# A change to a kernel

A Trainium2 kernel in raw Bass. Each change is traced through the code before it is run; then its result is given, and at the end why.

## The inputs

From the reference program:

~~~python
D_MODEL = 1024
BATCH = 1
SEQ = 512
DEPTH = 2
GRID_W = 64
CTX_LEN = 256
N_MIXERS = 2
N_HEADS = 16
HEAD_DIM = D_MODEL // N_HEADS
NA_KH = 8
NA_KW = 16
SWA_KV_HEADS = 4
SWA_GROUP = N_HEADS // SWA_KV_HEADS
SWA_WINDOW = 128
SWA_BLOCK = 128
D_FF = 4 * D_MODEL
ROPE_BASE = 10000.0
NORM_EPS = 1e-6
NEG_INF = -1e30
N_NA_LAYERS = (DEPTH + 1) // 2
N_SWA_LAYERS = DEPTH // 2
EPS = 1e-6
DA_HEADS = 8
DA_QK_DIM = 64
DA_V_DIM = 2 * DA_QK_DIM
DA_WIDTH = DA_HEADS * DA_V_DIM
Q_BLOCK = 128
ML_HEADS = 4
ML_QK_DIM = 128
ML_V_DIM = 256
ML_WIDTH = ML_HEADS * ML_V_DIM
ML_CHUNK = 128
CONV_WIDTH = 4
SG_GROUPS = 8
SG_CHUNK = 128
SG_WIDTH = 2 * D_MODEL
SG_GROUP_DIM = SG_WIDTH // SG_GROUPS
EVEN_SIZES = (
    DA_HEADS * 2 * DA_QK_DIM,
    DA_HEADS * 2 * DA_QK_DIM,
    DA_WIDTH,
    DA_WIDTH,
    2 * ML_HEADS * ML_QK_DIM,
    ML_WIDTH,
    ML_HEADS,
    ML_HEADS,
    ML_WIDTH,
    ML_WIDTH,
)
EVEN_IN = sum(EVEN_SIZES)
ODD_SIZES = (SG_WIDTH, SG_WIDTH, SG_WIDTH)
def setup_inputs(seed=0):
    out = dict(first_inputs(seed))
    for name, value in second_inputs(seed + 1).items():
        if name != "x":
            out[name + "_2"] = value
    return out
def setup_inputs(seed=0):
    import zlib
    import numpy as np
    out = dict(_drawn_inputs(seed))
    spreads = {}
    factors = {'g_mix': 8.0,
     'g_mlp': 2.837,
     'na_q_gain': 8.0,
     'na_k_gain': 8.0,
     'na_rpb': 8.0,
     'swa_q_gain': 8.0,
     'swa_k_gain': 8.0,
     'swa_sink': 8.0,
     'l0_b_igate_2': 64.0,
     'l0_conv_b_2': 28.59,
     'l0_lambda_q1_2': 18.622,
     'l0_lambda_k1_2': 3.608,
     'l0_lambda_q2_2': 3.496,
     'l0_lambda_k2_2': 200.0,
     'l1_sg_norm_g_2': 29.44,
     'l0_pre_g_2': 3.869,
     'l0_b_fgate_2': 3.567,
     'l0_da_head_g_2': 8.0,
     'l0_ml_head_g_2': 8.0,
     'l0_post_g_2': 6.79,
     'l1_pre_g_2': 4.105,
     'l1_b_spatial_2': 7.535,
     'l1_post_g_2': 7.058}
    for name, (base, spread) in spreads.items():
        noise = np.random.default_rng([zlib.crc32(name.encode()), seed]).standard_normal(out[name].shape)
        drawn = base * np.exp(spread * noise) if base else spread * noise
        out[name] = __import__('jax').numpy.asarray(drawn.astype(out[name].dtype))
    for name, factor in factors.items():
        out[name] = (out[name] * factor).astype(out[name].dtype)
    return out
~~~

## The kernel

This version passes the check below. Parts that the changes do not touch are left out, as marked.

~~~python
from contextlib import ExitStack
import numpy as np
import concourse.bass as bass
from concourse import mybir
ALU = mybir.AluOpType
ACT = mybir.ActivationFunctionType
F32 = mybir.dt.float32
F32R = mybir.dt.float32r
AX_X = mybir.AxisListType.X
P = 128
DM = 1024
KT = DM // P
LAT = 512
CTX = 256
TOK = LAT + CTX
# ... lines 16 to 23 left out
GRID_H, LOC = 8, 256
# ... lines 25 to 51 left out
class Steps:
    def __init__(self, sem):
        self.sem, self.base = sem, CREDIT
    def plan(self, before=(), body=(), rounds=0, after=()):
# ... lines 56 to 60 left out
    def at(self, name, i=None, back=0):
        before, body, after = self.parts
        if name in before:
            return self.base + before.index(name) + 1
        if name in after:
            return self.base + len(before) + len(body) * self.rounds + after.index(name) + 1
        const = self.base + len(before) + body.index(name) + 1 - back * len(body)
        return i * len(body) + const
    def so_far(self, i=None):
        before, body, _ = self.parts
# ... lines 71 to 83 left out
        before, body, _ = self.parts
        assert self.next == len(before) + len(body)
        self.next = len(before)
    def close(self):
        assert self.next == sum(map(len, self.parts)), (self.next, [x[-1:] for x in self.parts])
# ... lines 89 to 110 left out
def allocate(nc, ctx):
# ... lines 112 to 116 left out
    m.sem = sem
# ... lines 118 to 130 left out
    m.bank = ctx.enter_context(nc.psum_tensor("bank", [P, 8, 512], F32))
# ... lines 132 to 135 left out
    m.A, m.D, m.G, m.E = (Steps(sem(x)) for x in
                          ("scalar_steps", "vector_steps", "gpsimd_steps", "tensor_steps"))
# ... lines 138 to 184 left out
        ins = eng.tensor_tensor(m.wl[:, s, w], m.raw[:, s, w], m.wh[:, s, w].bitcast(F32), ALU.subtract)
# ... lines 186 to 242 left out
class Stats:
# ... lines 244 to 262 left out
    def sum(self, pe, outs):
        pe.wait_ge(*self.added(5))
        for x, part in enumerate((self.acc, self.sq[0], self.sq[1])):
            if x:
                pe.wait_ge(*self.squared(5 + x))
            for out, cut in outs:
                ins = pe.matmul(out, cst(self.m, "ones"), cut(part), start=(x == 0), stop=(x == 2))
        ins.then_inc(self.m.st_summed.sem)
# ... lines 271 to 342 left out
        ins = eng.tensor_tensor(m.wl[:, s, w], m.raw[:, s, w], m.wh[:, s, w].bitcast(F32), ALU.subtract)
# ... lines 344 to 563 left out
        m, at = self.m, self.step
# ... lines 565 to 598 left out
def mlp_stage(nc, m, layer, tok, rstd, first, second):
# ... lines 600 to 602 left out
    with ExitStack() as ctx:
# ... lines 604 to 642 left out
        with nc.Block() as block:
# ... lines 644 to 737 left out
            def _(pe):
# ... lines 739 to 807 left out
                after.sum(pe, [(m.lin[1][:, a:b], (lambda t, a=a, b=b: t[:, a:b]) if layer == 0 else (lambda t: t))
# ... lines 809 to 908 left out
class Attention:
    def __init__(self, sb, m, units, s_sb, sink=None, kn="kn", v_step="e_v"):
        self.m, self.units, self.s_sb, self.sink, self.kn, self.v_step = m, units, s_sb, sink, kn, v_step
# ... lines 912 to 919 left out
        for u in range(n):
# ... lines 921 to 927 left out
            e += [f"pt{u}"]
            self.order.append((f"pt{u}", (u + 1) % 2, "A"))
# ... lines 930 to 936 left out
    def near(self, u):
        return self.units[u]["near"]
    def max_names(self, u):
        return ([f"add{u}", f"ml{u}"] if self.near(u) else []) + [f"mc{u}", f"m{u}"] + (
            [f"mn{u}"] if self.sink is not None else [])
    def exp_names(self, u):
        return ([f"xa{u}"] if self.near(u) else []) + ([f"xs{u}"] if self.sink is not None else []) + [f"x{u}"]
    def norm_names(self, u):
        return ([f"sum{u}"] if self.near(u) else []) + [f"r{u}", f"n{u}"]
# ... lines 946 to 949 left out
    def soft(self, act, i, u):
        m, A, st = self.m, self.m.A, self.stat[:, u, :]
        act.wait_ge(m.D.sem, m.D.at(("mn" if self.sink is not None else "m") + str(u), i))
        act.wait_ge(*self.two_back(m.E, "pt", u, i))
        own(act, A, i)
        if self.near(u):
            w = self.near(u)[1] - self.near(u)[0]
# ... lines 957 to 962 left out
    def act(self, act, i, banks, pt_copies, y_rows, yh, y_tok, between):
        m, A = self.m, self.m.A
        self.soft(act, i, 0)
        for u in range(self.n):
            if u + 1 < self.n:
                self.soft(act, i, u + 1)
            act.wait_ge(m.E.sem, m.E.at(f"pt{u}", i))
            own(act, A, i)
            for dst, src in pt_copies(u, m.lin[banks.buffer(f"pt{u}")]):
# ... lines 972 to 975 left out
            if u % self.per == self.per - 1:
# ... lines 977 to 980 left out
                act.activation(yh(hd), m.lin[banks.buffer(f"y{hd}")][rows_, 0:y_tok], ACT.Copy).then_inc(
                    *A.mark(f"yh{hd}"))
    def maximum(self, dve, i, u, mask, ready):
        m, D = self.m, self.m.D
        bank, st = m.lin[2 + u % 2], self.stat[:, u, :]
# ... lines 986 to 988 left out
        near = self.near(u)
        if near:
            w = near[1] - near[0]
# ... lines 992 to 1005 left out
        elif near:
# ... lines 1007 to 1010 left out
    def normalise(self, dve, i, u):
# ... lines 1012 to 1014 left out
        w = self.near(u)[1] - self.near(u)[0] if self.near(u) else 0
        if w:
            if self.sink is not None:
                dve.tensor_scalar(st[:, 4:5], st[:, 4:5], st[:, 3:4], st[:, 6:7], ALU.add,
                                  ALU.add).then_inc(*D.mark(f"sum{u}"))
            else:
                dve.tensor_tensor(st[:, 4:5], st[:, 3:4], st[:, 4:5], ALU.add).then_inc(*D.mark(f"sum{u}"))
# ... lines 1022 to 1026 left out
    def dve(self, dve, i, banks, mask, ready, y_rows, yh, yl, y_tok):
# ... lines 1028 to 1030 left out
        for u in range(self.n):
# ... lines 1032 to 1034 left out
            if u % self.per == self.per - 1:
# ... lines 1036 to 1038 left out
                dve.tensor_tensor(yl(hd), m.lin[banks.buffer(f"y{hd}")][y_rows(hd), 0:y_tok],
                                  yh(hd).bitcast(F32), ALU.subtract).then_inc(*D.mark(f"e_y{hd}"))
    def scores(self, pe, i, u, query, keys):
# ... lines 1042 to 1045 left out
        bank, near = m.lin[2 + u % 2], self.near(u)
        if near:
            pe.matmul(bank[:, 0:near[1] - near[0]], query(u), keys(u, near[0], near[1]), start=True,
# ... lines 1049 to 1051 left out
    def pe(self, pe, i, banks, query, keys, weigh):
# ... lines 1053 to 1055 left out
        for u in range(self.n):
# ... lines 1057 to 1059 left out
            freed = banks.freed(f"pt{u}", i)
            if freed[0] is m.A.sem:
                pe.wait_ge(*freed)
            w = self.near(u)[1] - self.near(u)[0] if self.near(u) else 0
            cols = range(LAT - w, TOK, P)
            out = m.lin[banks.buffer(f"pt{u}")]
            for n, c in enumerate(cols):
                ins = pe.transpose(out[:, n * P:n * P + P], self.e[:, u % 2, c:c + P], cst(m, "ident"))
            ins.then_inc(*m.E.mark(f"pt{u}"))
            if u % self.per == self.per - 1:
                hd = u // self.per
                pe.wait_ge(m.A.sem, m.A.at(f"e_pt{u}", i))
                weigh(hd, m.lin[banks.buffer(f"y{hd}")]).then_inc(*m.E.mark(f"y{hd}"))
# ... lines 1073 to 1076 left out
        ins = dve.scalar_tensor_tensor(out=m.h[:, n, a:b], in0=m.lin[buffer][:, a:b],
                                       scalar=m.mod[:, layer, gate, n, w:w + 1], in1=m.h[:, n, a:b],
                                       op0=ALU.mult, op1=ALU.add)
    ins.then_inc(*m.D.mark(f"e_{name}"))
PER_UNIT = ("scored", "turned", "weighed", "maxed", "exped", "copied", "inverted", "normed")
class Count:
    def __init__(self, sem, base=0):
        self.sem, self.base = sem, base
    def at(self, n):
        return self.sem, self.base + n
class Linear:
    def __init__(self, m, banks, done, free):
        self.banks, self.done, self.free = [m.bank[:, b, :] for b in banks], done, free
        self.count = len(self.banks)
    def out(self, n):
        return self.banks[n % self.count]
# ... lines 1093 to 1111 left out
def na_stage(nc, m):
    A, D, E = m.A, m.D, m.E
    QK, NEAR = 3, 4
    with ExitStack() as ctx:
# ... lines 1116 to 1122 left out
        e = sb("e", [P, 2, LOC + CTX])
        pt = sb("pt", [P, 2, LOC + CTX])
        stat = sb("stat", [P, 2, 16])
        norm = Apply(m, m.rstd, TOK, lambda k, w: m.gsc[:, 0, 0, k, w:w + 1],
                     lambda k, w: m.mod[:, 0, 0, k, w:w + 1],
                     [pt[:, 0, :], pt[:, 1, :], s_sb[:, :, :].rearrange("p h n -> p (h n)")], by_columns=True)
        after = Stats(m, (qkn[:, 0, 0, :], qkn[:, 0, 1, :]), qkn[:, 1, 0, :], m.rstd[:, :])
        def count(name):
            return Count(m.sem("na_" + name))
# ... lines 1132 to 1136 left out
        scored, turned, weighed, maxed, exped, copied, inverted, normed = (m.shared(n) for n in PER_UNIT)
# ... lines 1138 to 1153 left out
        for n, at in ((3, (1, 3)), (4, (7,)), (5, (9,)), (6, (12,)), (7, (14,)), (8, (17,)), (9, (19,)), (10, (22,)),
                      (11, (24,)), (12, (27,)), (13, (29,)), (14, (32, 33)), (15, (35, 37))):
# ... lines 1156 to 1176 left out
        for u in range(PAIRS * (NEAR + 1)):
# ... lines 1178 to 1184 left out
            order += [("sum", chunk_at[u][1])] if u in chunk_at else []
        order += [("wo", 3, x) for x in range(12)]
        use = {x: n for n, x in enumerate(order)}
        landings = {f: 16 * (sum(2 if g[0] != "qk" else 1 for g in fills[fill[f] % 2:fill[f] + 1:2])) for f in fills}
# ... lines 1189 to 1194 left out
        def banks(G):
            return m.bank[:, 2 + 2 * (G % 3):4 + 2 * (G % 3), :]
# ... lines 1197 to 1210 left out
        with nc.Block() as block:
# ... lines 1212 to 1282 left out
            def _(act):
# ... lines 1284 to 1304 left out
                def values(j, p):
# ... lines 1306 to 1312 left out
                    elif p == 1:
# ... lines 1314 to 1319 left out
                def exps(G):
                    i, t = groups[G]
                    s, st = banks(G), stat[:, G % 2, :]
                    act.wait_ge(*maxed.at(G + 1))
                    if G:
                        act.wait_ge(*turned.at(G))
                    if t < NEAR:
# ... lines 1327 to 1329 left out
                        for hd in range(2):
                            ins = act.activation(e[:, hd, LOC:LOC + CTX], s[:, hd, LOC:LOC + CTX], ACT.Exp,
                                                 bias=st[:, 4 + hd:5 + hd], accum_out=st[:, 10 + hd:11 + hd])
                    else:
                        for hd in range(2):
                            for c in range(2):
                                q = 2 * hd + c
                                ins = act.activation(e[:, hd, c * CTX:c * CTX + CTX],
                                                     s[:, hd, c * CTX:c * CTX + CTX], ACT.Exp,
                                                     bias=st[:, 4 + q:5 + q], accum_out=st[:, 8 + q:9 + q])
                    ins.then_inc(exped.sem)
                def copy(G):
                    i, t = groups[G]
                    act.wait_ge(*turned.at(G + 1))
                    if G:
                        act.wait_ge(*weighed.at(G))
                    act.activation(pt[:, :, :], banks(G), ACT.Copy).then_inc(copied.sem)
                def high_y(G):
                    i, t = groups[G]
                    act.wait_ge(*weighed.at(G + 1))
                    if t < NEAR:
                        ins = act.activation(grid(yh[:, i % 4, 0:LAT])[:, :, 16 * t:16 * t + 16],
                                             columns_as_rows(banks(G)[:, 0, 0:P]), ACT.Copy)
                    else:
                        ins = act.activation(yh[:, i % 4, LAT:TOK], banks(G)[:, 0, 0:CTX], ACT.Copy)
# ... lines 1355 to 1406 left out
            def _(dve):
                def normalise_qk(i, p):
# ... lines 1409 to 1413 left out
                    else:
                        for x in range(2):
                            y, c = qk_part(i, p)[:, x, :], slice(x * CTX, x * CTX + CTX)
# ... lines 1417 to 1419 left out
                def maximum(G):
                    i, t = groups[G]
                    s, st = banks(G), stat[:, G % 2, :]
# ... lines 1423 to 1433 left out
                    dve.tensor_reduce(st[:, 2:4], s[:, :, LOC:LOC + CTX], AX_X, ALU.max, negate=True)
# ... lines 1435 to 1442 left out
                def normalise(G):
# ... lines 1444 to 1446 left out
                    if t < NEAR:
# ... lines 1448 to 1451 left out
                        for hd in range(2):
                            x = e[:, hd, local(t).start:LOC + CTX]
                            ins = dve.tensor_scalar(x, x, st[:, 12 + hd:13 + hd], None, ALU.mult)
                    else:
                        dve.reciprocal(st[:, 12:16], st[:, 8:12]).then_inc(inverted.sem)
                        dve.wait_ge(*inverted.at(G + 1))
                        for q in range(4):
                            x = e[:, q // 2, q % 2 * CTX:q % 2 * CTX + CTX]
                            ins = dve.tensor_scalar(x, x, st[:, 12 + q:13 + q], None, ALU.mult)
                    ins.then_inc(normed.sem)
                def low_y(G):
                    i, t = groups[G]
                    dve.wait_ge(*y_high.at(G + 1))
                    if t < NEAR:
                        hi, lo = (grid(y[:, i % 4, 0:LAT])[:, :, 16 * t:16 * t + 16] for y in (yh, yl))
                        o = columns_as_rows(banks(G)[:, 0, 0:P])
                    else:
                        hi, lo = (y[:, i % 4, LAT:TOK] for y in (yh, yl))
                        o = banks(G)[:, 0, 0:CTX]
                    dve.tensor_tensor(lo, o, hi.bitcast(F32), ALU.subtract).then_inc(set_free.sem)
                def gated(j, xs):
                    if j == 0:
                        dve.wait_ge(*lin.read(use["sum", 11]))
                    for y in xs:
# ... lines 1476 to 1483 left out
                        else:
                            for k in (2 * x, 2 * x + 1):
                                ins = dve.scalar_tensor_tensor(
                                    out=m.h[:, k, LAT:TOK], in0=lin.out(n)[:, k % 2 * CTX:k % 2 * CTX + CTX],
# ... lines 1488 to 1495 left out
                for G, (i, t) in enumerate(groups):
# ... lines 1497 to 1519 left out
                    if G in chunk_at:
                        c = chunk_at[G][1]
                        n = use["sum", c]
# ... lines 1523 to 1530 left out
            def _(pe):
# ... lines 1532 to 1548 left out
                def qk(i, p):
# ... lines 1550 to 1556 left out
                    for x in ((p,) if p < 2 else (0, 1)):
                        a, b = (0, LAT) if p < 2 else (LAT, TOK)
                        o = out if p < 2 else out[:, x * CTX:x * CTX + CTX]
# ... lines 1560 to 1584 left out
                def output(j, xs):
# ... lines 1586 to 1591 left out
                    for y in xs:
# ... lines 1593 to 1595 left out
                        for k in ((2 * x + u,) if u < 2 else (2 * x, 2 * x + 1)):
                            a, b = (0, LAT) if u < 2 else (LAT, TOK)
                            o = lin.out(n) if u < 2 else lin.out(n)[:, k % 2 * CTX:k % 2 * CTX + CTX]
# ... lines 1599 to 1604 left out
                def scores(G):
                    i, t = groups[G]
                    s = banks(G)
# ... lines 1608 to 1612 left out
                    if t < NEAR:
                        c = slice(t * P, t * P + P)
                        a, b = (GRID_H * x for x in NA_KEYS[t])
                        for o, keys in ((local(t), slice(a, b)), (slice(LOC, LOC + CTX), slice(LAT, TOK))):
# ... lines 1617 to 1619 left out
                    else:
                        for c in range(2):
                            for hd in range(2):
                                r = half(hd)
                                ins = pe.matmul(s[:, hd, c * CTX:c * CTX + CTX], q[r, LAT + c * P:LAT + c * P + P],
                                                k[r, LAT:TOK], start=True, stop=True)
                    ins.then_inc(scored.sem)
                def turn(G):
                    i, t = groups[G]
                    s = banks(G)
                    pe.wait_ge(*normed.at(G + 1))
                    for hd in range(2):
# ... lines 1632 to 1636 left out
                        else:
                            for b in range(2):
                                for c in range(2):
                                    o = (2 * b + c) * P
                                    ins = pe.transpose(s[:, hd, o:o + P],
                                                       e[:, hd, c * CTX + b * P:c * CTX + b * P + P], cst(m, "ident"))
                    ins.then_inc(turned.sem)
                def weigh(G):
                    i, t = groups[G]
                    s, vp = banks(G), v[:, i // 2 % 2, :, i % 2 * P:i % 2 * P + P]
# ... lines 1647 to 1650 left out
                    if t < NEAR:
                        blocks = [(tile, keys) for _, tile, keys in LOCAL[t]] + [(4, WHOLE), (5, WHOLE)]
                        for b, (tile, keys) in enumerate(blocks):
                            for hd in range(2):
                                r = half(hd)
                                ins = pe.matmul(s[r, 0, 0:P], vp[keys, tile, r], pt[keys, hd, b * P:b * P + P],
                                                start=(b == 0), stop=(b == 3))
                    else:
                        for b in range(2):
                            for hd in range(2):
                                r = half(hd)
                                ins = pe.matmul(s[r, 0, 0:CTX], vp[:, 4 + b, r], pt[:, hd, b * CTX:b * CTX + CTX],
                                                start=(b == 0), stop=(b == 1))
                    ins.then_inc(weighed.sem)
# ... lines 1665 to 1673 left out
                for G, (i, t) in enumerate(groups):
# ... lines 1675 to 1710 left out
                    if G in chunk_at:
                        c = chunk_at[G][1]
                        n = use["sum", c]
# ... lines 1714 to 1719 left out
                after.sum(pe, [(m.lin[1][:, a:b], lambda t, a=a, b=b: t[:, a:b]) for a, b, _ in spans(TOK)])
# ... lines 1721 to 1732 left out
def swa_stage(nc, m, rstd_u):
    A, D, E = m.A, m.D, m.E
    TILES, PRE = 4, N_ADA + 3 * PAIRS + 32
    with ExitStack() as ctx:
        sb = scratch(nc, ctx, m)
        v = sb("v", [P, 6, KV_HEADS * DH])
        kt = sb("k_rotated", [P, KV_HEADS, TOK])
        qt = sb("q_rotated", [P, 2, 2, LAT])
        yh, yl = sb("y_hi", [P, 4, LAT], F32R), sb("y_lo", [P, 4, LAT], F32R)
        x, sq = sb("x", [P, 2, LAT]), sb("sq", [P, 2, LAT])
        table, band = sb("cos_sin", [P, 2, LAT]), sb("band", [P, 3 * P])
        s_sb = sb("s", [P, 2, 3 * P + 1])
        e = sb("e", [P, 2, 3 * P + 1 + CTX])
        pt = sb("pt", [P, 3, LAT])
        stat = sb("stat", [P, 2, 16])
        norm = Apply(m, rstd_u, TOK, lambda k, w: m.gsc[:, 1, 0, k, w:w + 1],
                     lambda k, w: m.mod[:, 1, 0, k, w:w + 1], [pt[:, n, :] for n in range(3)] + [e[:, n, 0:LAT] for n in range(2)])
        after = late_stats(m)
        def count(name):
            return Count(m.sem("swa_" + name))
        chunk_in = [count("chunk_in0"), count("chunk_in1")]
        chunk_hi, chunk_lo = count("chunk_hi"), count("chunk_lo")
        tables_in = count("tables_in")
        lin_done, lin_free = count("lin_done"), [count("lin_free0"), count("lin_free1")]
# ... lines 1757 to 1762 stand in the diff
        A.plan()
        D.plan()
        E.plan()
        m.G.plan()
        fills = [("q", 0), ("kk", 0), ("vv", 0), ("q", 1), ("q", 2), ("wo", 0), ("q", 3), ("wo", 1), ("wo", 2), ("wo", 3)]
        fill = {f: n for n, f in enumerate(fills)}
        slot = dict(zip(fills, (0, 1, 0, 0, 0, 1, 0, 1, 0, 1)))
        earlier = {f: max((y for y in range(n) if slot[fills[y]] == slot[f]), default=None) for n, f in enumerate(fills)}
        split_at = {0: ("q", 1), 6: ("q", 2), 8: ("wo", 0), 13: ("q", 3), 17: ("wo", 1), 21: ("wo", 2), 25: ("wo", 3)}
        half_at = {6: ("kk", 1, 1, 2)}
        for u, f, p in ((0, ("kk", 1), 0), (2, ("q", 1), 0), (4, ("q", 1), 1), (8, ("q", 2), 0), (10, ("q", 2), 1),
                        (17, ("q", 3), 0), (19, ("q", 3), 1)):
            half_at.update({u: f + (p, 0), u + 1: f + (p, 1)})
        sums_at = {2: ("kk", 1, 0), 4: ("q", 1, 0), 6: ("q", 1, 1), 7: ("kk", 1, 1), 10: ("q", 2, 0), 12: ("q", 2, 1),
                   19: ("q", 3, 0), 21: ("q", 3, 1)}
        swaps_at = {u + 1: f for u, f in sums_at.items() if f != ("kk", 1, 1)}
        outputs_at = {12: (0, (0,)), 13: (0, (1,)), 14: (0, (2, 3)), 15: (0, (4, 5)), 16: (0, (6, 7)), 21: (1, (0, 1)),
                      22: (1, (2, 3)), 23: (1, (4, 5)), 24: (1, (6, 7)), 25: (2, (0,)), 26: (2, (1,)), 27: (2, (2,)),
# ... lines 1781 to 1786 stand in the diff
        rotated = {f: n for n, f in enumerate(f for f in ropes if f[0] == "q" or f[2] == 0)}
        order = [("q", 0, 0), ("q", 0, 1), ("kk", 0, 0), ("q", 0, 2), ("q", 0, 3), ("kk", 0, 1)]
        order += [("q", 0, 4), ("q", 0, 5), ("kk", 0, 2), ("kk", 0, 3), ("vv", 0, 0), ("kk", 0, 4)]
        order += [("vv", 0, 1), ("vv", 0, 2)]
        lane = {x: n % 2 for n, x in enumerate(order)}
        for u in range(PAIRS * TILES):
            if u in sums_at:
                kind, j, p = sums_at[u]
                order += [(kind, j, total_of[p])]
                lane[order[-1]] = item[kind, j, p] % 2
            if u in swaps_at:
                kind, j, p = swaps_at[u]
                order += [(kind, j, swap[p])]
                lane[order[-1]] = item[kind, j, p] % 2
            if u in half_at and half_at[u][3]:
                kind, j, p, _ = half_at[u]
                order += [(kind, j, proj[p])]
                lane[order[-1]] = item[kind, j, p] % 2
            for k in outputs_at.get(u, (0, ()))[1]:
                order += [("wo", outputs_at[u][0], k)]
                lane[order[-1]] = 1 - lane[order[-2]]
# ... lines 1808 to 1810 left out
        use = {x: n for n, x in enumerate(order)}
# ... lines 1812 to 1816 left out
        units = [(i, t) for i in range(PAIRS) for t in range(TILES)]
# ... lines 1818 to 1822 left out
        def width(f, p):
            return CTX if f[0] == "kk" and p else LAT
# ... lines 1825 to 1833 left out
        def banks(G):
            return m.bank[:, 2 + 3 * (G % 2):5 + 3 * (G % 2), :]
        def half(hd):
            return slice(DH * hd, DH * hd + DH)
        def near(t):
            a, b = max(0, t - 1) * P, min(4, t + 2) * P
            return a, b, b - a, a - (t - 1) * P
        def result(G):
            return banks(G)[:, 1 if near(units[G][1])[2] == CTX else 2, 0:P]
        def context_scores(s, t, hd):
            return s[:, hd, CTX:LAT] if near(t)[2] == CTX else s[:, 2, hd * CTX:hd * CTX + CTX]
        with nc.Block() as block:
            @block.sync
            def _(sp):
                def load(f):
# ... lines 1849 to 1853 left out
                    elif kind == "wo":
# ... lines 1855 to 1881 left out
            def _(act):
# ... lines 1883 to 1908 left out
                def values(p):
                    n = use["vv", 0, p]
                    act.wait_ge(*lin.ready(n))
                    act.wait_ge(*roped.at(2))
                    act.activation(v[:, 2 * p:2 * p + 2, :].rearrange("p t n -> p (t n)"), lin.out(n),
                                   ACT.Copy).then_inc(lin.free[lin.lane_of(n)].sem)
                def exps(G):
                    i, t = units[G]
                    s, st, w = banks(G), stat[:, G % 2, :], near(t)[2]
                    act.wait_ge(*maxed.at(G + 1))
                    if G:
                        act.wait_ge(*turned.at(G))
                    for hd in range(2):
                        act.activation(e[:, hd, 3 * P - w:3 * P + 1], s_sb[:, hd, 3 * P - w:3 * P + 1], ACT.Exp,
                                       bias=st[:, 4 + hd:5 + hd], accum_out=st[:, 8 + hd:9 + hd])
                    for hd in range(2):
                        ins = act.activation(e[:, hd, 3 * P + 1:3 * P + 1 + CTX], context_scores(s, t, hd), ACT.Exp,
                                             bias=st[:, 4 + hd:5 + hd], accum_out=st[:, 10 + hd:11 + hd])
                    ins.then_inc(exped.sem)
                def copy(G):
                    i, t = units[G]
                    s, w = banks(G), near(t)[2]
# ... lines 1931 to 1938 stand in the diff
                    ins.then_inc(copied.sem)
                def high_y(G):
                    i, t = units[G]
                    act.wait_ge(*weighed.at(G + 1))
                    act.activation(yh[:, i % 4, t * P:t * P + P], result(G), ACT.Copy).then_inc(y_high.sem)
                norm.act(act, 0, KT + 2)
                square(("q", 0), 0)
                square(("q", 0), 1)
                norm.act(act, KT + 2)
                square(("kk", 0), 0)
                rstd(("q", 0), 0)
                high(("vv", 0))
                square(("kk", 0), 1)
                rstd(("q", 0), 1)
                rstd(("kk", 0), 0)
                values(0)
                rstd(("kk", 0), 1)
                spread_keys(0)
                values(1)
                exps(0)
                values(2)
                for G, (i, t) in enumerate(units):
                    copy(G)
                    if G + 1 < len(units):
                        exps(G + 1)
                    if G in sums_at:
                        rstd(sums_at[G][0:2], sums_at[G][2])
                    if G in half_at and half_at[G][3] > 0:
                        square(half_at[G][0:2], half_at[G][2])
                    high_y(G)
                    if G in split_at:
                        high(split_at[G])
                    if G == 9:
                        spread_keys(1)
                act.wait_ge(*used(len(fills) - 2))
                split_hi(act, m, 0, 2, None)
                for k in range(KT):
                    act.wait_ge(*lin.read(use["wo", 3, k]))
                    after.square(act, k, quarters(m.h[:, k, 0:LAT]))
                act.wait_ge(*used(len(fills) - 1))
                split_hi(act, m, 1, 2, None)
# ... lines 1980 to 1985 stand in the diff
                def by_angle(f, p):
                    n, out, t = use[f + (swap[p],)], rotated_to(f, p), x_of(f, p)
                    dve.wait_ge(*lin.ready(n))
                    dve.tensor_tensor(out, lin.out(n), table[:, 1, :], ALU.mult).then_inc(lin.free[lin.lane_of(n)].sem)
                    dve.tensor_tensor(t, t, table[:, 0, :], ALU.mult).then_inc(by_cos.sem)
                def rotate(f, p):
                    n, out, r = use[f + (swap[p],)], rotated_to(f, p), rotated[f + (p,)]
                    dve.wait_ge(*lin.read(n))
                    dve.wait_ge(*by_cos.at(r + 1))
                    dve.tensor_tensor(out, out, x_of(f, p), ALU.add).then_inc(added.sem)
                    dve.wait_ge(*rstd_done.at(item[f + (p,)] + 1))
                    dve.wait_ge(*added.at(r + 1))
                    dve.tensor_tensor(out, out, sq_of(f, p), ALU.mult).then_inc(roped.sem)
                def context_keys(j):
                    f = ("kk", j)
                    dve.wait_ge(*rstd_done.at(item[f + (1,)] + 1))
                    dve.tensor_tensor(kt[:, 2 * j, LAT:TOK], x_of(f, 1), sq_of(f, 1), ALU.mult).then_inc(roped.sem)
                def maximum(G):
                    i, t = units[G]
                    s, st = banks(G), stat[:, G % 2, :]
                    a, b, w, o = near(t)
                    if G:
# ... lines 2008 to 2013 left out
                    c = s[:, 0:2, CTX:LAT] if w == CTX else s[:, 2, :].rearrange("p (h n) -> p h n", h=2)
                    dve.tensor_reduce(st[:, 2:4], c, AX_X, ALU.max, negate=True)
                    if w != CTX:
# ... lines 2017 to 2033 left out
                def normalise(G, hd):
                    w = near(units[G][1])[2]
                    y = e[:, hd, 3 * P - w:3 * P + 1 + CTX]
# ... lines 2037 to 2040 left out
                    dve.wait_ge(*y_high.at(G + 1))
                    dve.tensor_tensor(yl[:, i % 4, q], result(G), yh[:, i % 4, q].bitcast(F32),
                                      ALU.subtract).then_inc(set_free[G % 2].sem)
                def gated(j, k):
                    n = use["wo", j, k]
                    dve.wait_ge(*lin.ready(n))
                    dve.scalar_tensor_tensor(out=m.h[:, k, 0:LAT], in0=lin.out(n), scalar=m.mod[:, 1, 2, k, 0:1],
                                             in1=m.h[:, k, 0:LAT], op0=ALU.mult,
                                             op1=ALU.add).then_inc(lin.free[lin.lane_of(n)].sem)
                norm.dve(dve)
                dve.wait_ge(*tables_in.at(32))
                by_angle(("q", 0), 0)
                rotate(("q", 0), 0)
                by_angle(("q", 0), 1)
                rotate(("q", 0), 1)
                by_angle(("kk", 0), 0)
                rotate(("kk", 0), 0)
                context_keys(0)
                maximum(0)
                invert(0)
                normalise(0, 0)
                normalise(0, 1).then_inc(normed.sem)
# ... lines 2063 to 2068 stand in the diff
                        context_keys(sums_at[G - 1][1])
                    if G in swaps_at:
                        by_angle(swaps_at[G][0:2], swaps_at[G][2])
                    if G in outputs_at:
                        gated(outputs_at[G][0], outputs_at[G][1][0])
                    if not heavy(G) or G + 1 == len(units):
                        low_y(G)
                    if G + 1 < len(units):
                        invert(G + 1)
                        normalise(G + 1, 0)
                    if G + 1 < len(units) and heavy(G) and t in (0, 3):
                        low_y(G)
                    if G + 1 < len(units):
                        normalise(G + 1, 1).then_inc(normed.sem)
                    if G in outputs_at and len(outputs_at[G][1]) > 1:
                        gated(outputs_at[G][0], outputs_at[G][1][1])
                    if G + 1 < len(units) and heavy(G) and t in (1, 2):
                        low_y(G)
                for k in range(KT):
                    gated(3, k)
                    if k == 1:
                        dve.wait_ge(m.hi_split, m.s0 + 1)
# ... lines 2091 to 2097 left out
            def _(pe):
# ... lines 2099 to 2158 left out
                def values(p):
# ... lines 2160 to 2165 left out
                    for a in range(2):
                        o = lin.out(n)[:, a * CTX:a * CTX + CTX].rearrange("p (g n) -> p g n", g=KV_HEADS)
# ... lines 2168 to 2186 left out
                def scores(G):
                    i, t = units[G]
                    s, g = banks(G), i // 2
                    a, b, w, _ = near(t)
# ... lines 2191 to 2196 left out
                    if w == CTX:
# ... lines 2198 to 2211 left out
                                  stop=True).then_inc(last_near.sem)
                        pe.wait_ge(*first_ctx.at(2 * i + (t == 2) + 1))
                        pe.matmul(context_scores(s, t, 0), q[A_, c], key_half(g, 0, slice(LAT, TOK)), start=True,
                                  stop=True).then_inc(scored.sem)
                def turn(G):
                    i, t = units[G]
                    s, w = banks(G), near(t)[2]
                    pe.wait_ge(*normed.at(G + 1))
                    for hd in range(2):
                        for b in range(w // P):
                            pe.transpose(s[:, hd, b * P:b * P + P], e[:, hd, 3 * P - w + b * P:4 * P - w + b * P],
                                         cst(m, "ident"))
                        for b in range(2):
                            ins = pe.transpose(context_scores(s, t, hd)[:, b * P:b * P + P],
                                               e[:, hd, 3 * P + 1 + b * P:4 * P + 1 + b * P], cst(m, "ident"))
                    ins.then_inc(turned.sem)
                def weigh(G):
                    i, t = units[G]
                    s, g = banks(G), i // 2
                    a, b, w, _ = near(t)
                    pe.wait_ge(*copied.at(G + 1))
                    if G == 0:
# ... lines 2234 to 2239 stand in the diff
                            p = pt[:, hd, k * P:k * P + P] if k < n or w == CTX else pt[
                                :, 2, hd * CTX + (k - n) * P:hd * CTX + (k - n + 1) * P]
                            ins = pe.matmul(result(G)[half(hd), :], v[:, tile, g * DH:g * DH + DH], p, start=(k == 0),
                                            stop=(k == n + 1))
                    ins.then_inc(weighed.sem)
                keep_busy(pe, m, lin.out(0), 2)
                queries_first()
                keys(0, 0)
                sums(("q", 0), 0)
                swaps(("q", 0), 0)
                keys(0, 1)
                sums(("q", 0), 1)
                swaps(("q", 0), 1)
                sums(("kk", 0), 0)
                swaps(("kk", 0), 0)
                values(0)
                sums(("kk", 0), 1)
                values(1)
                scores(0)
                scores(1)
                values(2)
                for G, (i, t) in enumerate(units):
                    turn(G)
# ... lines 2263 to 2278 left out
                after.sum(pe, [(m.bank[:, 2, :], lambda t: t)])
# ... lines 2280 to 2289 left out
def diff_stage(nc, m, rstd_u):
# ... lines 2291 to 2293 left out
    with ExitStack() as ctx:
# ... lines 2295 to 2299 left out
        s_sb, e, pt = sb("s", [P, 2, LAT]), sb("e", [P, 2, LAT]), sb("pt", [P, LAT])
# ... lines 2301 to 2305 left out
        def count(name):
            return Count(m.sem("diff_" + name))
# ... lines 2308 to 2311 left out
        scored, turned, weighed, maxed, exped, copied, inverted, normed = (m.shared(n) for n in PER_UNIT)
# ... lines 2313 to 2331 left out
        for i in range(H):
            j = i // 2
            if i % 2 == 0:
                order += [("q", i + 1)] + ([("sum", i - 1)] if i else []) + [("k", i + 1), ("z", i)]
                order += [("z", i + 1)] if i + 2 < H else [("wo", j - 1, n) for n in beside_last[0]]
            elif i + 1 < H:
                order += [("wo", j - 1, n) for n in range(4)] if j else []
                order += [("sum", i - 1)]
                order += [("wo", j - 1, n) for n in range(4, KT)] if j else []
                order += [("q", i + 1), ("k", i + 1), ("vv", j + 1, 0), ("vv", j + 1, 1)]
            else:
                order += [("wo", j - 1, n) for n in beside_last[1]] + [("sum", i - 1)]
                order += [("wo", j - 1, n) for n in beside_last[2]] + [("z", i)]
                order += [("wo", j - 1, 6), ("sum", i), ("wo", j - 1, 7)]
        order += [("wo", H // 2 - 1, n) for n in range(KT)]
        use = {x: n for n, x in enumerate(order)}
# ... lines 2348 to 2353 left out
        units = [(i, t) for i in range(H) for t in range(TILES)]
        def used(n):
            return lin_done.at(last_use[fills[n][0]](fills[n][1]) + 1)
        def banks(G):
            return m.bank[:, 2 + 2 * (G % 2):4 + 2 * (G % 2), :]
# ... lines 2359 to 2362 left out
        with nc.Block() as block:
            @block.sync
            def _(sp):
                def load(f):
# ... lines 2367 to 2372 left out
                    elif kind == "wo":
# ... lines 2374 to 2397 left out
            def _(act):
# ... lines 2399 to 2425 left out
                def exps(G):
# ... lines 2427 to 2429 left out
                    if G:
                        act.wait_ge(*turned.at(G))
# ... lines 2432 to 2435 left out
                def copy(G):
                    i, t = units[G]
                    act.wait_ge(*turned.at(G + 1))
                    if G:
                        act.wait_ge(*weighed.at(G))
                    act.activation(pt[:, 0:(t + 1) * P], banks(G)[:, 0, 0:(t + 1) * P], ACT.Copy).then_inc(copied.sem)
                def squares(i):
                    act.wait_ge(*weighed.at(TILES * i + TILES))
# ... lines 2444 to 2447 left out
                def rstd(i):
                    n = use["sum", i]
# ... lines 2450 to 2526 left out
            def _(dve):
                def maximum(G):
                    i, t = units[G]
                    s, st, w = banks(G), stat[:, G % 2, :], (t + 1) * P
# ... lines 2531 to 2623 left out
            def _(pe):
# ... lines 2625 to 2675 left out
                def sums(i):
                    n = use["sum", i]
# ... lines 2678 to 2692 left out
                def scores(G):
                    i, t = units[G]
                    s, w = banks(G), (t + 1) * P
# ... lines 2696 to 2703 left out
                def turn(G):
                    i, t = units[G]
                    pe.wait_ge(*normed.at(G + 1))
                    for b in range(t + 1):
                        ins = pe.transpose(banks(G)[:, 0, b * P:b * P + P], e[:, 0, b * P:b * P + P], cst(m, "ident"))
                    ins.then_inc(turned.sem)
                def weigh(G):
# ... lines 2711 to 2717 left out
                    for b in range(t + 1):
                        ins = pe.matmul(o_bank(i)[:, t * P:t * P + P], v[:, i // 2 % 2, b, i % 2 * P:i % 2 * P + P],
                                        pt[:, b * P:b * P + P], start=(b == 0), stop=(b == t))
                    ins.then_inc(weighed.sem)
# ... lines 2722 to 2727 left out
                for G, (i, t) in enumerate(units):
# ... lines 2729 to 2742 left out
                    elif i + 1 < H:
# ... lines 2744 to 2781 left out
def mlstm_stage(nc, m, loaded):
    A, D, E = m.A, m.D, m.E
    H, NC, PRE = 4, LAT // P, N_ADA + 3 * PAIRS + 32 + 3 * KV_HEADS + 32 + 24
    with ExitStack() as ctx:
# ... lines 2786 to 2811 left out
        def count(name):
            return Count(m.sem("ml_" + name))
# ... lines 2814 to 2852 left out
        use = {y: n for n, y in enumerate(order)}
# ... lines 2854 to 2860 left out
        with nc.Block() as block:
# ... lines 2862 to 3267 left out
            def _(pe):
# ... lines 3269 to 3416 left out
                post.sum(pe, [(lin.out(n), lambda t: t)])
# ... lines 3418 to 3430 left out
def odd_stage(nc, m, post0, first_fills, out):
    NC, G, GD, PRE = LAT // P, 8, 256, N_ADA + 3 * PAIRS + 32 + 3 * KV_HEADS + 32 + 24 + 20
    with ExitStack() as ctx:
# ... lines 3434 to 3446 left out
        def count(name):
            return Count(m.sem("odd_" + name))
# ... lines 3449 to 3463 left out
        order = [("v", 0, c) for c in range(NC)] + [("sum",), ("columns",)]
# ... lines 3465 to 3469 left out
        use = {x: n for n, x in enumerate(order)}
# ... lines 3471 to 3475 left out
        def landed(n):
            return chunk_in[n % 2].at(16 * sum(2 if fills[x][0] == "v" else 1 for x in range(2 + n % 2, n + 1, 2)))
        def lower(n):
            return chunk_lo.at(n - 1)
        with nc.Block() as block:
# ... lines 3481 to 3514 left out
            def _(act):
# ... lines 3516 to 3530 left out
                act.wait_ge(*lin.ready(use["sum",]))
                act.activation(rstd[:, :], lin.out(use["sum",]), ACT.Ln, bias=m.misc[:, 0:1],
                               scale=1.0 / DM).then_inc(lin.free[use["sum",] % 8].sem)
                act.wait_ge(*lin.read(use["sum",]))
# ... lines 3535 to 3704 left out
            def _(pe):
# ... lines 3706 to 3708 left out
                def total_squares():
                    n = use["sum",]
# ... lines 3711 to 3788 left out
                keep_busy(pe, m, lin.out(use["sum",]), 4)
# ... lines 3790 to 3800 left out
                post1.sum(pe, [(lin.out(n), lambda t: t)])
# ... lines 3802 to 3931 left out
    both = np.concatenate([full[:, :, 1:15], full[:, :, 0:14]], axis=1)
# ... lines 3933 to 3940 left out
    for at, cols in ((0, w[:, 0:4]), (32, w[:, 4:8])):
# ... lines 3942 to 3954 left out
    ins = [nc.dram_tensor(n, a.shape, mybir.dt.from_np(a.dtype), kind="ExternalInput").ap()
           for n, a in arrays.items()]
# ... lines 3957 to 3961 left out
~~~

## The check

Each version is built for the chip and then run in the instruction-level simulator with its race detector on. The run must end, and the outputs must be finite and agree with the reference within bounds. A version can fail by a data race, a semaphore race, a deadlock, NaN or inf, wrong values, a read of memory that it has not written, or a refusal by the build. The simulator fills memory that was never written with NaN and refuses most reads of bytes that still belong to an earlier tile. The race detector takes semaphore waits and drains, with what follows from them, as order. Queue order serves between TensorE's matmuls and transposes, except in the row-tile case below; on another engine it does not order a compute instruction's write after an earlier compute instruction's read, whatever the distance. It also counts as data races, when nothing orders them, two engines on one PSUM bank and 32-partition quadrant, reads included; two matmuls from different row tiles of one tiling mode into one bank and quadrant; and two Pool instructions in which different Q7 cores both read or both write the same 16 partitions, the cores being counted from each operand's start partition. A wait on an engine's compute instruction covers its earlier compute instructions. Most reads of SBUF or PSUM bytes last written under another tensor's name are refused, padding included.

## Change 1, to the kernel above

~~~diff
--- before.py
+++ after.py
@@ -1757,6 +1757,7 @@
         squared, rstd_done = count("squared"), count("rstd")
         by_sin, by_cos, added, roped = count("by_sin"), count("by_cos"), count("added"), count("roped")
         first_ctx, last_near, spread = count("first_ctx"), count("last_near"), count("spread")
+        half_copied = count("half_copied")
         scored, turned, weighed, maxed, exped, copied, inverted, normed = (m.shared(n) for n in PER_UNIT)
         max_parts, summed = count("max_parts"), count("summed")
         y_high, set_free = count("y_high"), [count("set_free0"), count("set_free1")]
@@ -1781,6 +1782,8 @@
                       28: (2, (3,)), 29: (2, (4,)), 30: (2, (5, 6)), 31: (2, (7,))}
         def heavy(u):
             return u in half_at or len(outputs_at.get(u, (0, ()))[1]) > 1
+        def light(u):
+            return sum(not heavy(y) for y in range(u + 1))
         proj, total_of, swap = (0, 1), (2, 4), (3, 5)
         ropes = [("q", 0, 0), ("q", 0, 1), ("kk", 0, 0), ("kk", 0, 1)] + list(sums_at.values())
         item = {f: n for n, f in enumerate(ropes)}
@@ -1931,8 +1934,12 @@
                     act.wait_ge(*turned.at(G + 1))
                     if G:
                         act.wait_ge(*weighed.at(G))
-                    if w == CTX:
+                    if w == CTX and not heavy(G):
+                        ins = act.activation(pt[:, 0, :], s[:, 0, :], ACT.Copy)
+                    elif w == CTX:
                         ins = act.activation(pt[:, 0:2, :], s[:, 0:2, :], ACT.Copy)
+                    elif not heavy(G):
+                        ins = act.activation(pt[:, 0:2, 0:w], s[:, 0:2, 0:w], ACT.Copy)
                     else:
                         act.activation(pt[:, 0:2, 0:w], s[:, 0:2, 0:w], ACT.Copy)
                         ins = act.activation(pt[:, 2, :], s[:, 2, :], ACT.Copy)
@@ -1980,6 +1987,12 @@
                 after.root(act, quarters(m.bank[:, 2, :]))
             @block.vector
             def _(dve):
+                def copy_half(G):
+                    x = 1 if near(units[G][1])[2] == CTX else 2
+                    dve.wait_ge(*turned.at(G + 1))
+                    if G:
+                        dve.wait_ge(*weighed.at(G))
+                    dve.tensor_copy(pt[:, x, :], banks(G)[:, x, :]).then_inc(half_copied.sem)
                 def rotated_to(f, p):
                     kind, j = f
                     return kt[:, 2 * j, 0:LAT] if kind == "kk" else qt[:, j % 2, p, :]
@@ -2063,6 +2076,8 @@
                 for G, (i, t) in enumerate(units):
                     if G + 1 < len(units):
                         maximum(G + 1)
+                    if not heavy(G):
+                        copy_half(G)
                     if G - 1 in swaps_at:
                         rotate(swaps_at[G - 1][0:2], swaps_at[G - 1][2])
                     if G - 1 in sums_at and sums_at[G - 1][0:3:2] == ("kk", 1):
@@ -2234,6 +2249,8 @@
                         pe.wait_ge(*lin.read(use["vv", 0, 1]))
                         pe.wait_ge(*lin.read(use["vv", 0, 2]))
                     n = w // P
+                    if not heavy(G):
+                        pe.wait_ge(*half_copied.at(light(G)))
                     for k in range(n + 2):
                         tile = a // P + k if k < n else 4 + k - n
                         for hd in range(2):
~~~

### Trace

1. The hunks, in order.
- Hunk 1: new counter `half_copied`, semaphore "swa_half_copied", base 0.
- Hunk 2: `light(u)`, the number of non-heavy units in 0..u.
- Hunk 3: ScalarE `copy(G)` on non-heavy units copies only `pt[:, 0, :]` (w == CTX) or only `pt[:, 0:2, 0:w]` (w = 384).
- Hunk 4: VectorE `copy_half(G)` copies relative bank x (1 or 2) of `banks(G)` into `pt[:, x, :]` and increments `half_copied`.
- Hunk 5: `copy_half(G)` is called after `maximum(G + 1)` in the VectorE loop.
- Hunk 6: TensorE `weigh(G)` waits on `half_copied.at(light(G))`.

2. Which units are light. `half_at` holds 6 and the pairs starting at 0, 2, 4, 8, 10, 17, 19: 0 to 6, 8 to 11, 17 to 20. `outputs_at` entries with two items: 14, 15, 16, 21 to 24, 30. PAIRS is not printed; `outputs_at` reaches 31, which fits 32 units. Light units: 7, 12, 13, 25, 26, 27, 28, 29, 31, nine in all. `light` gives 1, 2, 3, 4, 5, 6, 7, 8, 9 at those units.

3. Geometry. `near(t)`: t=0 gives a=0, b=256, w=256; t=1 and t=2 give w=384; t=3 gives a=256, b=512, w=256. `banks(G)` is banks 2, 3, 4 for even G and 5, 6, 7 for odd G.
- G=7: t=3, x=1. ScalarE reads bank 5, VectorE bank 6, `result` is bank 6.
- G=12: t=0, x=1. ScalarE bank 2, VectorE bank 3, `result` bank 3.
- G=13: t=1, x=2. ScalarE banks 5 and 6, VectorE bank 7, `result` bank 7.
- G=26: t=2, x=2. ScalarE banks 2 and 3, VectorE bank 4.
- G=31: t=3, x=1. ScalarE bank 5, VectorE bank 6.

4. Coverage: is every column that `weigh` reads still written? For w == CTX, `p = pt[:, hd, k*P:k*P+P]`, k = 0..3, hd = 0, 1: hd 0 comes from ScalarE, hd 1 from VectorE, 512 columns each. For w = 384, k = 0..2 reads `pt[:, hd, 0:384]` from ScalarE, and k = 3, 4 reads `pt[:, 2, hd*256 + (k-3)*128 : ...]`, up to column 512, from VectorE. The PSUM sources are filled by `turn`: for w == CTX, columns 0:256 and `context_scores` 256:512 of both banks; otherwise bank 2 by `s[:, 2, hd*CTX:hd*CTX+CTX]`. The two engines together write exactly the old set.

5. Legality. `dve.tensor_copy(pt[:, x, :], banks(G)[:, x, :])` is a [128, 512] read of one PSUM bank into SBUF. The Trainium skill, "PSUM — Partial Sum Buffer", allows VectorE to read PSUM at element alignment with one PSUM tensor input. `m.bank` is F32; `pt` takes the default dtype of `sb`, defined in lines left out. The copy has a single input, and it is in PSUM, so no quadrant condition arises. One semaphore is added; the total cannot be formed from the printed lines.

6. Two engines on one bank: can the ScalarE copy and the VectorE copy meet? They are unordered, since both only wait on `turned.at(G + 1)` and `weighed.at(G)`. The Trainium skill, same page, says reads against reads on one bank and quadrant collide. By step 3 the banks differ in every light unit: relative 0 against 1, or 0 and 1 against 2. The SBUF destinations differ in the same way, so the pair is clean.

7. Other ScalarE accesses to bank x. Before: `exps(G)` reads `context_scores(s, t, hd)`, which lies in bank x for hd = 1, and for both hd when w = 384; its last instruction increments `exped`. `turn(G)` overwrites those columns after `normed.at(G + 1)`; the wait of `invert` on `exped` is in lines left out. `copy_half` waits on `turned.at(G + 1)`, so it sits behind the same transposes. After: `high_y(G)` reads `result(G)`, bank x, behind `weighed.at(G + 1)`, and `weigh(G)` now sits behind `half_copied`. In between, ScalarE runs `exps(G + 1)` on the other bank set and `high_y(G - 1)` on `result(G - 1)`, also the other set. Nothing from ScalarE lands on bank x in the window.

8. TensorE against the VectorE read. `weigh(G)` writes `result(G)`, columns 0:128 of bank x, and reads `pt[:, x]`. The wait `half_copied.at(light(G))` precedes the `for k` loop. At G=7 it asks for 1, met by the first copy; at G=13 for 3; at G=31 for 9, the last increment. Only VectorE increments the counter, once per light unit, in unit order, and the increment hangs on the copy itself. The second increment needs `turned.at(13)`, and `turn(12)` follows `weigh(7)` on the TensorE queue, so each wait has one increment that meets it. `scores(G + 2)` rewrites the bank set; its waits are in lines left out. `set_free[G % 2]` is incremented by `low_y(G)`, later on VectorE than `copy_half(G)`, and a wait on an engine's compute instruction covers its earlier compute instructions.

9. The VectorE write to `pt[:, x, :]`. Earlier reader: `weigh(G - 1)`, covered by `dve.wait_ge(*weighed.at(G))`; G is at least 7, so the wait is always emitted. Earlier writer: at G=7, ScalarE `copy(6)` wrote `pt[:, 0:2, 0:384]`; `weigh(6)` waited on `copied.at(7)`, so `weighed.at(7)` covers it. At G=13, `pt[:, 2]` was last written by `copy(10)`, further back in the same chain. Next writer: `copy(8)` writes `pt[:, 0:2, :]` after `weighed.at(8)`, which follows `half_copied` = 1. `norm` uses `pt` as scratch before the loop; `maximum(0)` and the first units follow it through the same counters. Both directions have a printed wait.

10. Neighbours on VectorE. In front is `maximum(G + 1)`, on `banks(G + 1)`, `s_sb` and `stat`; behind come `rotate`, `context_keys`, `by_angle`, `gated` and `low_y(G)`. None of the printed ones touches `pt`. `low_y(G)` reads bank x behind `y_high.at(G + 1)`, a read after a read on one engine with the TensorE write ordered between.

11. Deadlock: do the new waits close a cycle? `turned.at(G + 1)` needs `normed.at(G + 1)`, incremented in trip G - 1 of the VectorE loop, already behind. `weighed.at(G)` needs `weigh(G - 1)`, which needs `copied.at(G)` and possibly the earlier half copy. The TensorE loop prints `turn(G)` first; the rest, lines 2263 to 2278, is left out. The VectorE work newly behind `copy_half` at G=7 is `context_keys(sums_at[G - 1][1])` if its condition holds (`sums_at[6]` is ("q", 1, 1), so it does not) and `by_angle` for `swaps_at[7]`; at G=12 and 13 it is `gated`. All belong to trip G, after `turn(G)`. In light units `low_y(G)` already made VectorE wait for `weigh(G)` later in the same trip. In the other direction `weigh(G)` now needs `maximum(G + 1)`, hence `scores(G + 1)`; the prologue issues `scores(0)` and `scores(1)` before `turn(0)`, so scores run ahead of the weighing. A cycle would need a TensorE item before `turn(G)` that waits on trip-G VectorE work; such work already follows `maximum(G + 1)`, and the printed lines show no such item.

12. Weighing. No fault was found in the printed lines: coverage is complete, the banks are disjoint and the counts match. The riskiest new access is the VectorE read of bank x, which `weigh(G)` overwrites as `result(G)`; `pe.wait_ge(*half_copied.at(light(G)))` closes it. What remains open is the unprinted TensorE order. The forecast is a pass.

Verdict before the run: it passes the check (chance of passing: 88 in 100).

### Result

The version passed the check. It also gave the right result on a Trainium2 chip.

## Why change 1 passed

A near version failed with a data race:

~~~text
PsumBankConflict: PSUM bank conflict (core 0): PE WRITE(bank) and the earlier DVE READ(bank) both use PSUM bank 7, partitions 0-31, and nothing orders them: the earlier instruction is DVE instruction #1626 and engine PE is only synchronized with DVE instructions through #1619.
Prior Instruction I-9542 : DVE TensorCopy wait:S[late_weighed]>=53 out=[dt.float32@pt_4_set+1024:[[1536, 128], [1, 512]]] in=[dt.float32@bank_set+3584:[[4096, 128], [1, 512]]]  update:S[swa_half_copied]++1
[cut]
~~~

From that version to this one:

~~~diff
--- before.py
+++ after.py
@@ -2250,9 +2250,7 @@
                         pe.wait_ge(*lin.read(use["vv", 0, 2]))
                     n = w // P
-                    if not heavy(G) and w == CTX:
+                    if not heavy(G):
                         pe.wait_ge(*half_copied.at(light(G)))
                     for k in range(n + 2):
-                        if not heavy(G) and w != CTX and k == n:
-                            pe.wait_ge(*half_copied.at(light(G)))
                         tile = a // P + k if k < n else 4 + k - n
                         for hd in range(2):
~~~

The weak point is the PSUM bank that VectorE now reads. `result(G)` is `banks(G)[:, 1 if ... == CTX else 2, 0:P]`, the same relative bank as `x` in `copy_half`. So every matmul of `weigh(G)`, from k = 0 on, writes the bank being copied, not only those that read `pt[:, 2, ...]`. The deciding rule is in the Trainium skill, "PSUM — Partial Sum Buffer", and the message agrees: two engines on one bank and quadrant collide unless ordered. Here `pe.wait_ge(*half_copied.at(light(G)))` stands before `for k in range(n + 2)` for every light unit.

The near version waited there only for `w == CTX`; otherwise it waited at `k == n`, which guards the SBUF read alone. With w = 384, n = 3, so k = 0 to 2 wrote `result(G)` unordered, over columns 0:128 of the copy's source. The message fits: I-9542 reads `bank_set+3584`, 7 × 512, bank 7, writes `pt_4_set+1024`, 2 × 512, `pt[:, 2, :]`, and updates `swa_half_copied`. Relative bank 2 is bank 7 for odd G; the first light unit with w = 384 is G = 13. The PE write is not named in the printed part; it is likely the k = 0, hd = 0 matmul of `weigh(13)`. The near version on a chip: not run.

The trace in hindsight. Step 8 decided it: it saw that `weigh(G)` writes `result(G)` in bank x and that the `half_copied` wait precedes the whole `for k` loop. Step 3's bank 7 for G = 13 matches the near version's message. One detail of step 11 is wrong: `gated` is not the only VectorE work newly behind `copy_half` at G = 12 and 13. `sums_at[10]` and `sums_at[12]` put 11 and 13 in `swaps_at`, so `rotate` also follows at G = 12 and `by_angle` at G = 13. Its conclusion held, since the run ended. Steps 7, 8, 9 and 11 rested on left-out lines: the wait of `invert` on `exped`, the waits of `scores(G + 2)`, the order after `norm`, and the TensorE loop order. Step 2 inferred 32 units from `outputs_at`; step 5 left the dtype of `pt` and the semaphore total open. The pass settles these: the build accepted the kernel, the run ended, and no race was reported. The near message shows `pt` as float32.

To carry over. When a PSUM evacuation moves to another engine, check whether the consumer matmuls write their output into the bank being copied. If they do, in a quadrant that the copy reads, the order after the new copy (here a wait) must be in place before the first matmul into that bank and quadrant, not only before the first one that reads the copied SBUF data.
